# A change to a kernel

A Trainium2 kernel in raw Bass. Each change is traced through the code before it is run; then its result is given, and at the end why.

## The inputs

From the reference program:

~~~python
D_MODEL = 1024
BATCH = 1
SEQ = 256
DEPTH = 2
DEC_BATCH = 1
DEC_SEQ = 64
PAST_LEN = 256
CHUNK = 64
D_MIX = D_MODEL
CONV_DIM = D_MIX // 2
CONV_W = 3
GLA_HEADS = 4
GLA_DV = D_MIX - CONV_DIM
GLA_HEAD_V = GLA_DV // GLA_HEADS
GLA_HEAD_K = GLA_HEAD_V // 2
GLA_QK = GLA_HEADS * GLA_HEAD_K
GATE_RANK = 16
GATE_TEMP = 16.0
D_FF = 3584
N_EXPERTS = 8
TOP_K = 2
N_DENSE = (DEPTH + 1) // 2
N_MOE = DEPTH // 2
ALPHA = (2 * DEPTH) ** 0.25
BETA = (8 * DEPTH) ** -0.25
LN_EPS = 1e-5
IN_COLS = 3 * CONV_DIM + 2 * GLA_QK + 2 * GLA_DV + GATE_RANK
IN_SPLITS = (CONV_DIM, 2 * CONV_DIM, 3 * CONV_DIM, 3 * CONV_DIM + GLA_QK, 3 * CONV_DIM + 2 * GLA_QK,
             3 * CONV_DIM + 2 * GLA_QK + GLA_DV, 3 * CONV_DIM + 2 * GLA_QK + 2 * GLA_DV)
kernel_name = "hymba_conv_gla_deepnorm_stream_step"
_drawn_inputs = setup_inputs
def setup_inputs(seed: int = 0) -> dict:
    key = jax.random.key(seed)
    ks = jax.random.split(key, 24)
    f32 = jnp.float32
    def nrm(k, shape, scale):
        return jax.random.normal(k, shape, f32) * scale
    return {
        "x_prompt": nrm(ks[0], (BATCH, SEQ, D_MODEL), 1.0),
        "x_sample": nrm(ks[1], (DEC_BATCH, DEC_SEQ, D_MODEL), 1.0),
        "cache_conv": nrm(ks[2], (DEPTH, DEC_BATCH, CONV_W - 1, CONV_DIM), 1.0),
        "state_gla": nrm(ks[3], (DEPTH, DEC_BATCH, GLA_HEADS, GLA_HEAD_K, GLA_HEAD_V), 0.5),
        "ln_mix_g": 1.0 + nrm(ks[4], (DEPTH, D_MODEL), 0.02),
        "ln_mix_b": nrm(ks[5], (DEPTH, D_MODEL), 0.02),
        "w_in": nrm(ks[6], (DEPTH, D_MODEL, IN_COLS), D_MODEL ** -0.5),
        "w_alpha2": nrm(ks[7], (DEPTH, GATE_RANK, GLA_QK), GATE_RANK ** -0.5),
        "b_alpha": nrm(ks[8], (DEPTH, GLA_QK), 0.1),
        "conv_w": nrm(ks[9], (DEPTH, CONV_W, CONV_DIM), CONV_W ** -0.5),
        "gla_norm_g": 1.0 + nrm(ks[10], (DEPTH, GLA_HEAD_V), 0.02),
        "w_out": nrm(ks[11], (DEPTH, D_MIX, D_MODEL), BETA * D_MIX ** -0.5),
        "ln_ffn_g": 1.0 + nrm(ks[12], (DEPTH, D_MODEL), 0.02),
        "ln_ffn_b": nrm(ks[13], (DEPTH, D_MODEL), 0.02),
        "ffn_w_gate": nrm(ks[14], (N_DENSE, D_MODEL, D_FF), D_MODEL ** -0.5),
        "ffn_w_up": nrm(ks[15], (N_DENSE, D_MODEL, D_FF), D_MODEL ** -0.5),
        "ffn_w_down": nrm(ks[16], (N_DENSE, D_FF, D_MODEL), BETA * D_FF ** -0.5),
        "moe_router": nrm(ks[17], (N_MOE, D_MODEL, N_EXPERTS), D_MODEL ** -0.5),
        "moe_w_gate": nrm(ks[18], (N_MOE, N_EXPERTS, D_MODEL, D_FF), D_MODEL ** -0.5),
        "moe_w_up": nrm(ks[19], (N_MOE, N_EXPERTS, D_MODEL, D_FF), D_MODEL ** -0.5),
        "moe_w_down": nrm(ks[20], (N_MOE, N_EXPERTS, D_FF, D_MODEL), BETA * D_FF ** -0.5),
    }
def setup_inputs(seed=0):
    import zlib
    import numpy as np
    out = dict(_drawn_inputs(seed))
    spreads = {}
    factors = {'gla_norm_g': 6.596}
    for name, (base, spread) in spreads.items():
        noise = np.random.default_rng([zlib.crc32(name.encode()), seed]).standard_normal(out[name].shape)
        drawn = base * np.exp(spread * noise) if base else spread * noise
        out[name] = jnp.asarray(drawn.astype(out[name].dtype))
    for name, factor in factors.items():
        out[name] = (out[name] * factor).astype(out[name].dtype)
    return out
~~~

## The kernel

This version passes the check below. Parts that the changes do not touch are left out, as marked.

~~~python
from contextlib import ExitStack
import concourse.bass as bass
from concourse import mybir
F32 = mybir.dt.float32
F32R = mybir.dt.float32r
I32 = mybir.dt.int32
ALU = mybir.AluOpType
ACT = mybir.ActivationFunctionType
AXX = mybir.AxisListType.X
P = 128
UNIT = 2048
RAW = 6
# ... lines 13 to 16 left out
def hybrid_stream_step(nc, x_prompt, x_sample, cache_conv, state_gla, ln_mix_g, ln_mix_b, w_in, w_alpha2,
# ... lines 18 to 22 left out
    T = SEQ + DEC
# ... lines 24 to 31 left out
    KT = D // P
# ... lines 33 to 91 left out
    with ctx:
        def sb(name, shape, dt=F32):
            return ctx.enter_context(nc.sbuf_tensor(name, shape, dt))
        def sem(name):
            return ctx.enter_context(nc.semaphore(name))
# ... lines 97 to 103 left out
        before = sb("before", [P, P])
# ... lines 105 to 119 left out
        sq = u_mem[:, 0:3 * T].rearrange("p (t c) -> p t c", t=3)
# ... lines 121 to 219 left out
        qpos = sbl("qpos", [P, TT, E])
        over_n = sbl("over_n", [P, 2 * E])
        over_k = sbl("over_k", [P, 3])
        src_at = sbl("src_at", [P, SRC])
        src_on = sbl("src_on", [P, SRC])
        slot_of = sbl("slot_of", [P, ROOM, SRC])
        qsh = sbl("qsh", [P, TT, SRC])
        csh = sbl("csh", [P, TT, SRC])
        wide = sbl("wide", [P, TT * ROOM, SRC])
        q_tab = sbl("q_tab", [P, TT, SLOTS])
        g_tab = sbl("g_tab", [P, TT, SLOTS])
        row_of = sbl("row_of", [P, TT, SLOTS])
        row_in = sbl("row_in", [P, TT, SLOTS])
        row_at = sbl("row_at", [P, 3, TT])
        gate_at = sbl("gate_at", [P, 3, TT])
        in_6 = sbl("in_6", [P, TT])
        row_i = sbl("row_i", [P, 3, TT], I32)
        ctl_f = sbl("ctl_f", [P, 16])
        ctl = sbl("ctl", [1, 16], I32)
        rs_tok = sbl("rs_tok", [P, TT])
        acc_sum = sbl("acc_sum", [P, TT])
        ys_sums = sbl("ys_sums", [P, 4])
        ys_sum = sbl("ys_sum", [P, 1])
        sq_sums = sbl("sq_sums", [P, TT, 2])
        neg_mean = sbl("neg_mean", [P, TT])
        eps_1 = sbl("eps_1", [P, TT])
        pick_g = x[:, :, :].rearrange("p k t -> p (k t)")[:, 2 * D:2 * D + TT * P].rearrange("p (t s) -> p t s", t=TT)
        gb_rows = x[:, :, :].rearrange("p k t -> p (k t)")[:, 0:2 * D].rearrange("p (a d) -> p a d", a=2)
        lgT = hm[0:E, 0, 0:T]
        y_park = nc.dram_tensor("y_park", [SLOTS * P, D], F32).ap()
        ps = [ctx.enter_context(nc.psum_tensor(f"ps{b}", [P, 512], F32)) for b in range(8)]
        raw_landed = [sem(f"raw_landed{r}") for r in range(RAW)]
        hi_ready, lo_ready, unit_used = sem("hi_ready"), sem("lo_ready"), sem("unit_used")
        prm_landed, small_landed, state_landed, half_landed = (sem(n) for n in (
            "prm_landed", "small_landed", "state_landed", "half_landed"))
        x_landed = [[sem(f"x_landed{h}_{t}") for t in range(TT)] for h in range(2)]
        const_step, const_ready = sem("const_step"), sem("const_ready")
        lr_split = sem("lr_split")
        prm_turned, prm_ready, x_turned = sem("prm_turned"), sem("prm_ready"), sem("x_turned")
        x_ready, xh_ready, xl_ready = sem("x_ready"), sem("xh_ready"), sem("xl_ready")
        tile_done = sem("tile_done")
        summed, sq_summed, squared, mean_done, msq_done, mean_sq, var_step, ln_var, rstd_ready, centered, scaled = (
            sem(n) for n in ("summed", "sq_summed", "squared", "mean_done", "msq_done", "mean_sq", "var_step", "ln_var",
                             "rstd_ready", "centered", "scaled"))
        by_layer = lambda name: [sem(f"{name}{l}") for l in range(DEPTH)]
        proj_ready, lr_done, lr_ready, z_done, gate_act, gate_dve = (by_layer(n) for n in (
            "proj_ready", "lr_done", "lr_ready", "z_done", "gate_act", "gate_dve"))
        kd_turned, v_turned, kd_read, v_read, score_done, score_read = (by_layer(n) for n in (
            "kd_turned", "v_turned", "kd_read", "v_read", "score_done", "score_read"))
        ds_done, st_step, o_done, o_read, o_sq, ms_done, ms_act, og_step = (by_layer(n) for n in (
            "ds_done", "st_step", "o_done", "o_read", "o_sq", "ms_done", "ms_act", "og_step"))
        silu_done, cv_step, y_conv, rows_ready, rows_turned, rowsT_ready, yh_ready, yl_ready, r_ready = (
# ... lines 272 to 277 stand in the diff
            "ctl_ready"))
        pick_ready, xg_hi_ready, gb_landed = sem("pick_ready"), sem("xg_hi_ready"), sem("gb_landed")
        job_done, job_read, m_silu, m_hid, hT_hi_ready = (sem(n) for n in (
            "job_done", "job_read", "m_silu", "m_hid", "hT_hi_ready"))
        ys_ready, ys_done, ys_hi_ready, ys_lo_ready = (sem(n) for n in (
            "ys_ready", "ys_done", "ys_hi_ready", "ys_lo_ready"))
        y_parked, last_parked, rows_known, acc_ready, combined, acc_hi_ready, acc_lo_ready = (sem(n) for n in (
            "y_parked", "last_parked", "rows_known", "acc_ready", "combined", "acc_hi_ready",
            "acc_lo_ready"))
        y_fetched = [[sem(f"y_fetched{m}_{t}") for t in range(TT)] for m in range(2)]
        gT_hi_ready = sem("gT_hi_ready")
        r_tok, sum_ready, mean_tok, mean_ready, sq_tok, ln_tok, rs_ready, z_ready = (sem(n) for n in (
            "r_tok", "sum_ready", "mean_tok", "mean_ready", "sq_tok", "ln_tok", "rs_ready", "z_ready"))
        y_ready, y_stored, stored = sem("y_ready"), sem("y_stored"), sem("stored")
        def slot(t, n, ring, a):
            return t[:, (n % ring) * UNIT:(n % ring + 1) * UNIT].rearrange("p (a c) -> p a c", a=a)
        def flat(t, n, ring):
            return t[:, (n % ring) * UNIT:(n % ring + 1) * UNIT]
        def part(t, n, ring, h):
            return flat(t, n, ring)[:, UNIT // 2 * h:UNIT // 2 * h + UNIT // 2]
        def upto(n, i, per):
            return n if i is None else i * per + n
        ST_STEPS = 1 + PAIRS * (NCH - 1)
        LAYER_STORES = 2 + 2 * PAIRS
        GD_Q, GD_KD = 7, 8
        TD_IN, TD_OUT = [0, 68], [12, 80]
        TD_FFN, TD_CHUNK = 16, 7
        UNITS_OUT = 4
        BUSY = {"x lands": 5, "x tile": 2, "first unit": 1, "norm": 19, "logits": 9, "first gather": 5}
        RT_LOGITS, RT_SEL, RT_DIFF = 2, 11, 23
        XT_ORDER = [0, 2, 4, 1, 3, 5]
        XT_BANK = {0: 6, 2: 7, 4: 3, 1: 4, 3: 5, 5: 2}
        SMALL_LOADS = 4
        GATHERS = KT // 2
        OUT_BANKS = [(0, 1), (2, 3), (6, 7)]
# ... lines 313 to 318 stand in the diff
        def og_tile(k):
            if k >= CT:
                return og[:, k - CT, :]
            return proj[:, TCB[k // 2] + k % 2, :]
        def y_hi(k):
            return y_split[:, k - CT if k >= CT else 2 * CT + (k // 2) * 4 + k % 2, :]
        def y_lo(k):
            return y_split[:, k if k >= CT else 2 * CT + (k // 2) * 4 + 2 + k % 2, :]
        block = ctx.enter_context(nc.Block())
        @block.sync
        def _(sp):
            def load(n, src, a, i=None, per=0):
                if n >= RAW:
                    sp.wait_ge(lo_ready, upto(2 * (n - RAW + 1), i, 2 * per))
                sp.dma_start(slot(raw, n, RAW, a), src).then_inc(raw_landed[n % RAW], 16)
            def layer_units(l, between, loaded=0):
                for j, col in enumerate(IN_UNITS):
                    if j < loaded:
                        continue
                    if j in between:
                        between[j]()
                    load(U_IN[l] + j, w_in[l, :, col:col + 256].rearrange("(k p) c -> p k c", p=P), KT)
                for j in range(4):
                    load(U_OUT[l] + j, w_out[l, :, 256 * j:256 * j + 256].rearrange("(k p) c -> p k c", p=P), KT)
            def parameters():
                row = 0
                for v, rows_of in ((ln_mix_g, "l (k p) -> (l k) p"), (ln_mix_b, "l (k p) -> (l k) p"),
                                   (ln_ffn_g, "l (k p) -> (l k) p"), (ln_ffn_b, "l (k p) -> (l k) p"),
                                   (b_alpha, "l (k p) -> (l k) p"), (conv_w, "l i (k p) -> (l i k) p"),
                                   (gla_norm_g, "l p -> l p"), (cache_conv, "l b r (k p) -> (l b r k) p")):
                    src = v if v is gla_norm_g else v.rearrange(rows_of, p=P)
                    sp.dma_start(prow[row:row + src.shape[0], :], src).then_inc(prm_landed, 16)
                    row += src.shape[0]
                sp.dma_start(w_lr[:], w_in[:, :, AL:AL + RANK].rearrange("l (k p) r -> p l k r", p=P)
                              ).then_inc(small_landed, 16)
                for part in range(2):
                    sp.dma_start(w_a2[RANK * part:RANK * part + RANK, :, :], w_alpha2.rearrange("l r c -> r l c")
                                 ).then_inc(small_landed, 16)
                sp.dma_start(w_rt, moe_router[0].rearrange("(k p) e -> p k e", p=P)).then_inc(small_landed, 16)
            def given_states():
                for l in range(DEPTH):
                    for h in range(PAIRS):
                        sp.dma_start(given[:, l, h, :], state_gla[l, 0, 2 * h:2 * h + 2].rearrange(
                            "a k v -> (a k) v")).then_inc(state_landed, 16)
            for h, landed in enumerate((half_landed, raw_landed[0])):
                cols = slice(D // 2 * h, D // 2 * h + D // 2)
                for t in range(TT):
                    src = x_prompt[0, P * t:P * t + P, cols] if t < TT - 1 else x_sample[0, :, cols]
                    sp.dma_start(x_in[0:TOK[t], t, cols], src).then_inc(x_landed[h][t], 16)
                k = slice(KT // 2 * h, KT // 2 * h + KT // 2)
                src = w_in[0, P * k.start:P * k.stop, IN_UNITS[0]:IN_UNITS[0] + 256]
                sp.dma_start(slot(raw, 0, RAW, KT)[:, k, :], src.rearrange("(k p) c -> p k c", p=P)).then_inc(landed, 16)
# ... lines 371 to 401 left out
                with sp.Fori(BASE, pairs) as i:
                    e = [sp.value_load(ctl[0:1, bass.ds(i * 2 - (STATIC - a), 1)], min_val=0, max_val=E - 1)
                         for a in range(2)]
                    pair_units(i, e)
            pair_units(pairs, (E - 2, E - 1))
            for t in range(TT):
                for half in range(2):
                    cols = slice(D // 2 * half, D // 2 * half + D // 2)
                    sp.wait_ge(y_ready, 2 * t + half + 1)
                    dst = y_prompt[0, P * t:P * t + P, cols] if t < TT - 1 else y_sample[0, :, cols]
                    sp.dma_start(dst, y_out[0:TOK[t], t, cols]).then_inc(y_stored, 16)
            sp.wait_ge(y_stored, 16 * 2 * TT)
        @block.gpsimd
        def _(pool):
            done = 0
            def const(ins):
                nonlocal done
                done += 1
                ins.then_inc(const_step, 1)
                pool.wait_ge(const_step, done)
            const(pool.memset(ident[:], 0.0))
            const(pool.affine_select(out=ident[:], in_=ident[:], compare_op=ALU.not_equal, fill=1.0, base=0,
                                     pattern=[[-1, P]], channel_multiplier=1))
            const(pool.memset(mean_d[:], 1.0 / D))
            const(pool.memset(w_wide[:, KT * E:], 0.0))
            const(pool.memset(ones[:], 1.0))
            const(pool.memset(cst[:, 0:1], LN_EPS))
            const(pool.memset(cst[:, 1:2], 1.0))
            const(pool.memset(keep[:], 1.0))
            const(pool.memset(keep[:].rearrange("p (c t) -> p c t", t=CHUNK)[:, :, 0:1], 0.0))
            const(pool.affine_select(out=before[:], in_=ones[:], compare_op=ALU.is_gt, fill=0.0, base=0,
                                     pattern=[[1, P]], channel_multiplier=-1))
            const(pool.memset(lower_e[:], 1.0))
            const(pool.affine_select(out=lower_e[:], in_=lower_e[:], compare_op=ALU.is_gt, fill=0.0, base=0,
                                     pattern=[[1, E], [-1, E]], channel_multiplier=0))
            const(pool.iota(more_no[:], pattern=[[1, ROOM], [0, SRC]], base=0, channel_multiplier=0,
                            allow_small_or_imprecise_dtypes=True))
            const(pool.iota(exp_no[:, 0:2 * E].rearrange("p (j e) -> p j e", j=2), pattern=[[0, 2], [1, E]], base=0,
                            channel_multiplier=0, allow_small_or_imprecise_dtypes=True))
            const(pool.memset(exp_no[:, 2 * E:SRC], 0.0))
            const(pool.iota(item_no[:], pattern=[[P, SLOTS]], base=0, channel_multiplier=0,
                            allow_small_or_imprecise_dtypes=True))
            const(pool.iota(slot_no[:], pattern=[[1, P]], base=1, channel_multiplier=0,
                            allow_small_or_imprecise_dtypes=True))
            const(pool.memset(causal[:], 1))
            const(pool.affine_select(out=causal[:], in_=causal[:], compare_op=ALU.is_ge, fill=0.0, base=0,
                                     pattern=[[1, P]], channel_multiplier=-1))
            const(pool.memset(causal[0:CHUNK, CHUNK:P], 0))
            pool.memset(v_tok[CHUNK:P, TT - 1, :], 0.0).then_inc(const_ready, 1)
            def add_bias(stage, o_b, scale):
                for k in range(KT):
                    pool.wait_ge(xl_ready, KT * (stage + 1) + k + 1)
# ... lines 454 to 459 stand in the diff
                pool.wait_ge(rowsT_ready[l], 1)
                n = (CONV_W - 1) * CT
                store(cache_prompt[l, 0].rearrange("r (t p) -> (r t) p", p=P), rowsT[0:n, :])
                store(cache_sample[l, 0].rearrange("r (t p) -> (r t) p", p=P), rowsT[n:2 * n, :])
                pool.wait_ge(st_step[l], ST_STEPS)
                for h in range(PAIRS):
# ... lines 466 to 476 stand in the diff
                                         gT_lo[:, T:TT * P].bitcast(F32))):
                if n:
                    pool.wait_ge(cleared, n)
                pool.memset(rows_of, 0.0).then_inc(cleared, 1)
            pool.wait_ge(y_parked, 16)
            pool.wait_ge(ctl_ready, 1)
            pairs = pool.value_load(ctl[0:1, N_AT:N_AT + 1], min_val=BASE, max_val=BASE + MORE // 2)
            def park(i, a, parked):
                pool.wait_ge(ys_ready, upto(2 * a + 3, i, 4))
                row = pool.snap(i * (2 * P) + a * P)
                pool.dma_start(y_park[bass.ds(row, P), :], ys[:]).then_inc(parked, 16)
            def fetch(m, y):
                for t in range(TT):
                    n = TOK[t]
                    pool.indirect_dma_start(out=y[0:n, t, :], out_offset=None, in_=y_park[:, :],
                                            in_offset=bass.IndirectOffsetOnAxis(ap=row_i[0:n, m, t:t + 1], axis=0)
                                            ).then_inc(y_fetched[m][t], 16)
            with pool.Fori(0, pairs) as i:
                park(i, 0, y_parked)
                park(i, 1, y_parked)
                pool.wait_ge(y_parked, upto(48, i, 32))
            pool.wait_ge(rows_known, 1)
            fetch(0, y_1)
            park(pairs, 0, last_parked)
            pool.wait_ge(last_parked, 16)
            fetch(1, y_2)
            for t in range(TT):
                pool.wait_ge(y_fetched[1][t], 16)
            pool.wait_ge(stored, 16 * LAYER_STORES * DEPTH)
        @block.tensor
        def _(pe):
            def split_product(out, pairs, start, stop):
                for j, (wh, wl, hi, lo) in enumerate(pairs):
                    pe.matmul(out, wh, hi, start=start and j == 0, stop=False)
                    pe.matmul(out, wh, lo, start=False, stop=False)
                    mm = pe.matmul(out, wl, hi, start=False, stop=stop and j == len(pairs) - 1)
                return mm
            def two_tiles(n, wait_input, order=range(KT), hi=None, lo=None):
                for j, k in enumerate(order):
                    wait_input(j)
                    for half in range(2):
                        cols = slice(P * half, P * half + P)
                        pair = (slot(whi, n, SPLIT, KT)[:, k, cols], slot(wlo, n, SPLIT, KT)[:, k, cols],
                                hi(k) if hi else x_hi(k), lo(k) if lo else x_lo(k))
                        mm = split_product(ps[half][:, 0:T], [pair], j == 0, j == KT - 1)
                        if j == KT - 1:
                            mm.then_inc(unit_used, 2) if half else mm.then_inc(tile_done, 1)
            def x_hi(k):
                return xh[:, k, :]
            def x_lo(k):
                return xl[:, k, :]
            def by_tile(n, a, half, hi=x_hi, lo=x_lo):
# ... lines 529 to 557 left out
            def norm(stage, wait_last):
                idle = ps[0 if stage == 3 else 7]
                pe.wait_ge(summed, (KT - 1) * (stage + 1))
# ... lines 561 to 563 left out
                pe.wait_ge(squared, KT * (stage + 1))
                pe.matmul(ps[5][:, 0:T], mean_d[:], sq[:, (KT - 1) % 3, :], start=True, stop=False)
                pe.wait_ge(sq_summed, (KT - 1) * (stage + 1))
                pe.matmul(ps[5][:, 0:T], mean_d[:], sq_sum, start=False, stop=True).then_inc(msq_done, 1)
# ... lines 568 to 885 left out
                mm.then_inc(mean_tok, 1)
                pe.wait_ge(ys_lo_ready, 2)
                for t in range(TT):
                    newest(1, t)
            turned = {}
            mixer(0)
            dense_mixer()
            mixer(1)
            router()
            pair(0, PAIR, first=True)
            pe.wait_ge(ctl_ready, 1)
            pairs = pe.value_load(ctl[0:1, N_AT:N_AT + 1], min_val=BASE, max_val=BASE + MORE // 2)
            pair(1, PAIR)
            with pe.Fori(2, pairs) as i:
                pair(i, PAIR)
            pair(pairs, FINAL)
            combine()
        @block.scalar
        def _(act):
            def round_unit(n, i=None, per=0):
                act.wait_ge(raw_landed[n % RAW], upto(16 * (n // RAW + 1), i, 16 * (per // RAW)))
                if n < U_MOE:
                    if n >= SPLIT:
                        act.wait_ge(unit_used, upto(2 * (n - SPLIT + 1), i, 2 * per))
                    act.activation(flat(whi, n, SPLIT), flat(raw, n, RAW), ACT.Copy).then_inc(hi_ready, 2)
                    return
                for h in range(2):
                    act.wait_ge(unit_used, upto(2 * (n - SPLIT) + h + 1, i, 2 * per))
                    act.activation(part(whi, n, SPLIT, h), part(raw, n, RAW, h), ACT.Copy).then_inc(hi_ready, 1)
            def per_column(v, n):
                return prm[:, v + n:v + n + 1]
            act.preload_act_table_set(LOG_EXP)
            for h, landed in enumerate((half_landed, raw_landed[0])):
                for k in range(KT // 2 * h, KT // 2 * h + KT // 2):
                    act.wait_ge(x_turned, k + 1)
                    act.activation(xh[:, k, :], ps[X_BANK[k]][:, 0:T], ACT.Copy).then_inc(xh_ready, 1)
                act.wait_ge(landed, 16)
                act.activation(part(whi, 0, SPLIT, h), part(raw, 0, RAW, h), ACT.Copy).then_inc(hi_ready, 1)
            round_unit(1)
            act.wait_ge(small_landed, 16 * SMALL_LOADS)
            act.activation(w_parts[:, :, :, 0:RANK], w_lr, ACT.Copy).then_inc(lr_split, 1)
            def turned_hi(n):
                j = XT_ORDER[n]
                t, half = j // 2, j % 2
                act.wait_ge(xt_done, n + 1)
                act.activation(xt_hi[0:TOK[t], t, 512 * half:512 * half + 512], ps[XT_BANK[j]][0:TOK[t], :], ACT.Copy
                               ).then_inc(xth_ready, 1)
            def square(stage, k):
                if k > 2:
                    act.wait_ge(sq_summed, (KT - 1) * stage + k - 2)
                act.activation(sq[:, k % 3, :], x[:, k, :], ACT.Square).then_inc(squared, 1)
            def norm(stage, o_b, split):
# ... lines 938 to 943 stand in the diff
                act.activation(rstd[:], rstd[:], ACT.Exp, scale=-0.5).then_inc(rstd_ready, 1)
                if stage == 1:
                    round_unit(U_IN[1] + 1)
                if split:
                    for k in range(KT):
                        act.wait_ge(scaled, KT * stage + k + 1)
                        act.activation(xh[:, k, :], x[:, k, :], ACT.Identity,
                                       bias=per_column(o_b, KT * (stage // 2) + k)).then_inc(xh_ready, 1)
                    return
                for k in range(KT):
                    act.wait_ge(scaled, KT * stage + k + 1)
                    act.activation(x[:, k, :], x[:, k, :], ACT.Identity, bias=per_column(o_b, KT * (stage // 2) + k)
                                   ).then_inc(x_ready, 1)
                    if k >= KT - TT:
                        turned_hi(k - (KT - TT))
            def mixer(l):
                def low_rank():
                    if l == 0:
                        act.wait_ge(prm_turned, 1)
                        act.activation(prm[:], ps[5][:, 0:N_PRM], ACT.Copy).then_inc(prm_ready, 1)
                    act.wait_ge(lr_done[l], 1)
                    act.activation(lrT[:], ps[4][0:LRC, 0:T], ACT.Copy).then_inc(lr_ready[l], 1)
                def z():
                    if l == 0:
                        act.wait_ge(prm_ready, 1)
                    for h in range(PAIRS):
                        act.wait_ge(z_done[l], h + 1)
                        act.activation(ga[:, h, :], ps[5 + h][:, 0:T], ACT.Identity,
                                       bias=per_column(o_ba, PAIRS * l + h)).then_inc(gate_act[l], 1)
                def softplus():
                    act.wait_ge(gate_dve[l], 1)
                    act.activation(gc, gc, ACT.Exp, scale=-1.0).then_inc(gate_act[l], 1)
                    act.wait_ge(gate_act[l], 3)
                    act.activation(gc, gc, ACT.Ln, bias=cst[:, 1:2]).then_inc(gate_act[l], 1)
                def exps():
                    act.wait_ge(gate_dve[l], 4)
                    act.activation(ga[:], gb, ACT.Exp, scale=1.0 / GATE_TEMP).then_inc(gate_act[l], 1)
                    act.activation(gc, gb, ACT.Exp, scale=-1.0 / GATE_TEMP).then_inc(gate_act[l], 1)
                def exp_rest():
                    act.wait_ge(gate_dve[l], 7)
                    act.activation(gc, gc, ACT.Exp, scale=1.0 / GATE_TEMP).then_inc(gate_act[l], 1)
                def read_v():
                    for t in range(2):
                        act.wait_ge(v_turned[l], t + 1)
                        act.activation(v_tok[:, t, :], ps[6 + t][:], ACT.Copy).then_inc(v_read[l], 1)
                def read_v_sample():
                    act.wait_ge(v_turned[l], 3)
                    act.activation(v_tok[0:DEC, TT - 1, :], ps[6][0:DEC, :], ACT.Copy).then_inc(v_read[l], 1)
                def silu():
                    act.wait_ge(proj_ready[l], TG + VT)
                    act.activation(proj[:, TG:TG + VT, :], proj[:, TG:TG + VT, :], ACT.Silu).then_inc(silu_done[l], 1)
                def squares():
# ... lines 996 to 1009 left out
                def round_y(order):
                    def run():
                        for k in order:
# ... lines 1013 to 1016 left out
                            act.activation(y_hi(k), og_tile(k), ACT.Copy).then_inc(yh_ready[l], 1)
# ... lines 1018 to 1021 left out
                for u in range(12):
# ... lines 1023 to 1027 left out
                    for half in range(2):
# ... lines 1029 to 1032 left out
                        act.activation(proj[:, 2 * u + half, :], ps[(2 * u + half) % 4][:, 0:T], ACT.Copy
# ... lines 1034 to 1046 left out
                act.activation(rowsT[:], ps[6][0:2 * (CONV_W - 1) * CT, 0:P], ACT.Copy).then_inc(rowsT_ready[l], 1)
                norm(2 * l, o_mix_b, l == 0)
            def dense_mixer():
                def chunk(c, last=False):
                    for j in range(PER_CHUNK):
# ... lines 1052 to 1062 left out
                        elif j in (1, 3):
                            for half in range(2):
                                act.wait_ge(d_hid, upto(2 * q + half + 1, c, 4))
                                act.activation(hh[:, 2 * q + half, :], hid[:, half, :], ACT.Copy).then_inc(d_hh, 1)
# ... lines 1067 to 1076 left out
            def router():
                def kept(n):
# ... lines 1079 to 1081 left out
                    act.activation(acc[0:TOK[t], t, 512 * half:512 * half + 512], ps[XT_BANK[j]][0:TOK[t], :], ACT.Copy,
# ... lines 1083 to 1098 left out
                act.activation(ident_r[:], ident[:], ACT.Copy).then_inc(ys_ready, 1)
            def hi_of_pair(g, bank):
                act.activation(xg[:, 2 * g:2 * g + 2, 0, :], bank[:].rearrange("p (k s) -> p k s", k=2), ACT.Copy
                               ).then_inc(xg_hi_ready, 1)
            def pair(i, steps, first=False):
                last = steps is FINAL
                unit, job = 0, GATHERS
                for part, c, half in steps:
                    if part in ("gate", "up", "down"):
# ... lines 1108 to 1117 left out
                        if last and part == "up" and half and c >= PC - TT:
                            t = c - (PC - TT)
                            act.wait_ge(combined, TT + t + 1)
                            act.activation(acc_hi[:, t, :], acc[:, t, :], ACT.Copy).then_inc(acc_hi_ready, 1)
                        if part == "down" and half and c % FC == FC - 1:
                            a = c // FC
                            if last and a:
                                for d in range(2):
                                    act.wait_ge(ys_done, d + 1)
                                    act.activation(ys_hi[:, 512 * d:512 * d + 512], ps[4 + d][:], ACT.Copy,
# ... lines 1128 to 1131 left out
                            for d in range(2):
                                act.activation(ys[:, 512 * d:512 * d + 512], ps[4 + d][:], ACT.Copy
# ... lines 1134 to 1138 left out
                    if part == "T":
                        act.activation(hT_hi[:, c % 2, :, :].rearrange("p f s -> p (f s)"), bank[:], ACT.Copy
                                       ).then_inc(hT_hi_ready, 1)
                    elif part == "GT":
                        act.activation(gT_hi[:, 0:T], bank[:, 0:T], ACT.Copy).then_inc(gT_hi_ready, 1)
# ... lines 1144 to 1175 left out
        def _(dve):
            def rest_unit(n, i=None, per=0):
                if n < U_MOE:
                    dve.wait_ge(hi_ready, upto(2 * (n + 1), i, 2 * per))
                    dve.tensor_tensor(flat(wlo, n, SPLIT), flat(raw, n, RAW), flat(whi, n, SPLIT).bitcast(F32),
                                      ALU.subtract).then_inc(lo_ready, 2)
                    return
                for h in range(2):
                    dve.wait_ge(hi_ready, upto(2 * n + h + 1, i, 2 * per))
                    dve.tensor_tensor(part(wlo, n, SPLIT, h), part(raw, n, RAW, h), part(whi, n, SPLIT, h).bitcast(F32),
                                      ALU.subtract).then_inc(lo_ready, 1)
            def per_column(v, n):
                return prm[:, v + n:v + n + 1]
            dve.memset(score[:], 0.0).then_inc(d_added, KT)
            def rest(k):
                dve.wait_ge(xh_ready, k + 1)
                dve.tensor_tensor(xl[:, k, :], ps[X_BANK[k]][:, 0:T], xh[:, k, :].bitcast(F32), ALU.subtract
                                  ).then_inc(xl_ready, 1)
            def whole(k):
                dve.wait_ge(xh_ready, k + 1)
                dve.tensor_copy(x[:, k, :], ps[X_BANK[k]][:, 0:T]).then_inc(x_ready, 1)
            def rest_of_first(h):
                dve.wait_ge(hi_ready, h + 1)
                dve.tensor_tensor(part(wlo, 0, SPLIT, h), part(raw, 0, RAW, h), part(whi, 0, SPLIT, h).bitcast(F32),
                                  ALU.subtract).then_inc(lo_ready, 1)
            for k in range(KT // 2):
                rest(k)
            whole(0)
            whole(1)
            rest_of_first(0)
            for k in range(KT // 2, KT):
                rest(k)
            rest_of_first(1)
            for k in (4, 5, 2, 3, 6, 7):
                whole(k)
            rest_unit(1)
            dve.memset(w_split[:, DEPTH * KT * LRC:].bitcast(F32), 0.0)
            dve.wait_ge(lr_split, 1)
            dve.tensor_tensor(w_parts[:, :, :, RANK:LRC], w_lr, w_parts[:, :, :, 0:RANK].bitcast(F32), ALU.subtract
                              ).then_inc(lr_split, 1)
            def add_to_sums(stage, k):
                if k < KT - 1:
                    if k:
                        dve.wait_ge(summed, (KT - 1) * stage + k)
                        dve.tensor_tensor(rstd[:], rstd[:], x[:, k, :], ALU.add).then_inc(summed, 1)
                    else:
                        dve.tensor_copy(rstd[:], x[:, k, :]).then_inc(summed, 1)
            def add_to_squares(stage, k):
                dve.wait_ge(squared, KT * stage + k + 1)
                if k:
                    dve.wait_ge(sq_summed, (KT - 1) * stage + k)
                    dve.tensor_tensor(sq_sum, sq_sum, sq[:, k % 3, :], ALU.add).then_inc(sq_summed, 1)
                else:
                    dve.tensor_copy(sq_sum, sq[:, k, :]).then_inc(sq_summed, 1)
            def norm(stage, o_g, o_b, split):
                dve.wait_ge(msq_done, stage + 1)
                dve.wait_ge(mean_sq, stage + 1)
                dve.scalar_tensor_tensor(out=sq[:, 2, :], in0=sq[:, 0, :], scalar=-1.0, in1=ps[5][:, 0:T], op0=ALU.mult,
                                         op1=ALU.add).then_inc(var_step, 1)
                dve.wait_ge(var_step, 2 * stage + 1)
# ... lines 1236 to 1241 stand in the diff
                def rest(k):
                    dve.wait_ge(xh_ready, KT * (stage + 1) + k + 1)
                    dve.scalar_tensor_tensor(out=xl[:, k, :], in0=x[:, k, :],
                                             scalar=per_column(o_b, KT * (stage // 2) + k),
# ... lines 1246 to 1254 stand in the diff
                    if split and k > 1:
                        rest(k - 2)
                if split:
                    rest(KT - 2)
                    rest(KT - 1)
            def mixer(l):
                def absolute():
                    dve.wait_ge(gate_act[l], PAIRS)
                    dve.scalar_tensor_tensor(out=gc, in0=ga[:], scalar=-1.0, in1=ga[:], op0=ALU.mult, op1=ALU.max
                                             ).then_inc(gate_dve[l], 1)
                def log_gates():
                    dve.wait_ge(gate_act[l], 4)
                    dve.scalar_tensor_tensor(out=ga[:], in0=ga[:], scalar=0.0, in1=gc, op0=ALU.min,
                                             op1=ALU.subtract).then_inc(gate_dve[l], 1)
                    dve.wait_ge(gate_dve[l], 2)
                    for h in range(PAIRS):
                        dve.tensor_tensor_scan(gb[:, h, :], keep[:], ga[:, h, :], 0.0, ALU.mult, ALU.add
                                               ).then_inc(gate_dve[l], 1)
                def gated_qk():
                    dve.wait_ge(gate_act[l], 6)
                    dve.wait_ge(proj_ready[l], TK + PAIRS)
                    q, k = proj[:, TQ:TQ + PAIRS, :], proj[:, TK:TK + PAIRS, :]
                    dve.scalar_tensor_tensor(out=q, in0=q, scalar=DK ** -0.5, in1=ga[:], op0=ALU.mult, op1=ALU.mult
                                             ).then_inc(gate_dve[l], 1)
                    dve.tensor_tensor(kg[:], k, gc, ALU.mult).then_inc(gate_dve[l], 1)
                    dve.wait_ge(gate_dve[l], 6)
                    b = gb.rearrange("p h (c t) -> p h c t", t=CHUNK)
                    dve.tensor_tensor(gc.rearrange("p h (c t) -> p h c t", t=CHUNK),
                                      b[:, :, :, CHUNK - 1:CHUNK].to_broadcast([P, PAIRS, NCH, CHUNK]), b,
                                      ALU.subtract).then_inc(gate_dve[l], 1)
                def kd():
                    dve.wait_ge(gate_act[l], 7)
                    k = proj[:, TK:TK + PAIRS, :]
                    dve.tensor_tensor(k, k, gc, ALU.mult).then_inc(gate_dve[l], 1)
                def read_kd():
                    dve.wait_ge(kd_turned[l], 1)
                    dve.tensor_copy(kd_tok[:, 0:512], ps[4][:]).then_inc(kd_read[l], 1)
                    dve.wait_ge(kd_turned[l], 2)
                    dve.tensor_copy(kd_tok[0:DEC, 512:768], ps[5][0:DEC, 0:256]).then_inc(kd_read[l], 1)
                def mask_scores():
                    for par in range(2):
                        dve.wait_ge(score_done[l], par + 1)
                        for t in range(2):
                            mm = dve.copy_predicated(
                                score[:, t, par::2, :], causal[:].unsqueeze(1).to_broadcast([P, 2, P]),
                                ps[4 + par][:, 256 * t:256 * t + 256].rearrange("p (h i) -> p h i", h=2))
                        mm.then_inc(score_read[l], 1)
                def state_chain():
                    for par in range(2):
                        dve.wait_ge(score_done[l], 3 + par)
                        dve.copy_predicated(
                            score[0:DEC, TT - 1, par::2, 0:CHUNK],
# ... lines 1307 to 1393 left out
                def rest_y(places):
                    def run():
                        for j in places:
                            k = Y_ORDER[j]
                            dve.wait_ge(yh_ready[l], j + 1)
                            dve.tensor_tensor(y_lo(k), og_tile(k), y_hi(k).bitcast(F32), ALU.subtract
# ... lines 1400 to 1433 left out
            def dense_mixer():
                def chunk(c, last=False):
                    for j in range(PER_CHUNK):
# ... lines 1437 to 1439 left out
                        if j in (1, 3):
# ... lines 1441 to 1449 left out
                            for half in range(2):
                                dve.wait_ge(d_hh, upto(2 * q + half + 1, c, 4))
                                dve.tensor_tensor(hl[:, 2 * q + half, :], hid[:, half, :],
                                                  hh[:, 2 * q + half, :].bitcast(F32), ALU.subtract).then_inc(d_hl, 1)
# ... lines 1454 to 1475 left out
            def router():
                n = 0
                def xt_rest(first, end):
                    for m in range(first, end):
# ... lines 1480 to 1483 left out
                        dve.tensor_tensor(xt_lo[0:TOK[t], t, cols], ps[XT_BANK[j]][0:TOK[t], :],
                                          xt_hi[0:TOK[t], t, cols].bitcast(F32), ALU.subtract).then_inc(xtl_ready, 1)
# ... lines 1486 to 1535 left out
                step(dve.tensor_tensor(top[:, 2, :], top[:, 1, :], top[:, 0, :], ALU.subtract))
# ... lines 1537 to 1591 left out
            def lo_of_pair(g, bank):
                dve.tensor_tensor(xg[:, 2 * g:2 * g + 2, 1, :], bank[:].rearrange("p (k s) -> p k s", k=2),
                                  xg[:, 2 * g:2 * g + 2, 0, :].bitcast(F32), ALU.subtract).then_inc(job_read, 1)
# ... lines 1595 to 1599 left out
            def rows_of_tokens(c, step):
# ... lines 1601 to 1613 left out
                elif c == 1:
# ... lines 1615 to 1618 left out
                    step(dve.tensor_tensor(row_1, row_1, row_2, ALU.subtract))
                    step(dve.tensor_tensor(row_in[:], row_of[:], row_2.unsqueeze(2).to_broadcast(full), ALU.is_equal))
                    step(dve.tensor_tensor(row_in[:], row_in[:], g_tab[:], ALU.mult))
                elif c == 2:
                    step(dve.tensor_reduce(gate_2, row_in[:], AXX, ALU.add))
                    step(dve.tensor_reduce(gate_1, g_tab[:], AXX, ALU.add))
                    step(dve.tensor_tensor(gate_1, gate_1, gate_2, ALU.subtract))
# ... lines 1626 to 1649 left out
            def pair(i, steps, step, first=False):
                last = steps is FINAL
                unit, job, turns = 0, GATHERS, 0
                for part, c, half in steps:
                    if part in ("gate", "up", "down"):
# ... lines 1655 to 1658 left out
                        if part == "up" and half:
# ... lines 1660 to 1673 left out
                            if last and c >= PC - TT:
                                t = c - (PC - TT)
                                dve.wait_ge(acc_hi_ready, t + 1)
                                dve.tensor_tensor(acc_lo[:, t, :], acc[:, t, :], acc_hi[:, t, :].bitcast(F32), ALU.subtract
# ... lines 1678 to 1681 left out
                    if part == "T":
                        turns += 1
                        dve.wait_ge(hT_hi_ready, upto(turns, i, PC))
                        dve.tensor_tensor(hT_lo[:, c % 2, :, :].rearrange("p f s -> p (f s)"), bank[:],
                                          hT_hi[:, c % 2, :, :].rearrange("p f s -> p (f s)").bitcast(F32), ALU.subtract
                                          ).then_inc(job_read, 1)
                    elif part == "GT":
                        dve.wait_ge(gT_hi_ready, 1)
                        dve.tensor_tensor(gT_lo[:, 0:T], bank[:, 0:T], gT_hi[:, 0:T].bitcast(F32), ALU.subtract
# ... lines 1691 to 1694 left out
            def final_norm():
                halves = [slice(512 * d, 512 * d + 512) for d in range(2)]
                for d, cols in enumerate(halves):
                    dve.wait_ge(ys_hi_ready, d + 1)
                    dve.scalar_tensor_tensor(out=ys_lo[:, cols], in0=ps[4 + d][:], scalar=1.0,
                                             in1=ys_hi[:, cols].bitcast(F32), op0=ALU.mult, op1=ALU.subtract,
# ... lines 1701 to 1765 left out
~~~

## The check

Each version is built for the chip and then run in the instruction-level simulator with its race detector on. The run must end, and the outputs must be finite and agree with the reference within bounds. A version can fail by a data race, a semaphore race, a deadlock, NaN or inf, wrong values, a read of memory that it has not written, or a refusal by the build. The simulator fills memory that was never written with NaN and refuses most reads of bytes that still belong to an earlier tile. The race detector takes semaphore waits and drains, with what follows from them, as order. Queue order serves between TensorE's matmuls and transposes, except in the row-tile case below; on another engine it does not order a compute instruction's write after an earlier compute instruction's read, whatever the distance. It also counts as data races, when nothing orders them, two engines on one PSUM bank and 32-partition quadrant, reads included; two matmuls from different row tiles of one tiling mode into one bank and quadrant; and two Pool instructions in which different Q7 cores both read or both write the same 16 partitions, the cores being counted from each operand's start partition. A wait on an engine's compute instruction covers its earlier compute instructions. Most reads of SBUF or PSUM bytes last written under another tensor's name are refused, padding included.

## Change 1, to the kernel above

~~~diff
--- before.py
+++ after.py
@@ -272,6 +272,7 @@
             by_layer(n) for n in ("silu_done", "cv_step", "y_conv", "rows_ready", "rows_turned", "rowsT_ready",
                                   "yh_ready", "yl_ready", "r_ready"))
         d_silu, d_hid, d_hh, d_hl, d_added = (sem(n) for n in ("d_silu", "d_hid", "d_hh", "d_hl", "d_added"))
+        mean_copied, centered_late = sem("mean_copied"), sem("centered_late")
         lg_turned, cleared = sem("lg_turned"), sem("cleared")
         lg_done, xt_done, xth_ready, xtl_ready, rt_step, rt_exp, pos_done, ctl_ready = (sem(n) for n in (
             "lg_done", "xt_done", "xth_ready", "xtl_ready", "rt_step", "rt_exp", "pos_done",
@@ -313,6 +314,7 @@
         N_AT = 4
         Y_ORDER = [4, 5, 6, 7, 0, 1, 2, 3]
         HEAD = 3
+        OWN = 5
         FIRST_OUT = 4
         X_EARLY = 6
         X_BANK = [4, 5, 6, 7, 2, 3, 4, 5]
@@ -454,6 +456,10 @@
                     at = o_b + KT * (stage // 2) + k
                     pool.tensor_scalar(x[:, k, :], x[:, k, :], prm[:, at:at + 1], scale, ALU.add, ALU.mult
                                        ).then_inc(x_ready, 1)
+            def late_centers(stage):
+                pool.wait_ge(mean_copied, stage + 1)
+                for k in range(OWN, KT):
+                    pool.tensor_tensor(x[:, k, :], x[:, k, :], sq[:, 1, :], ALU.subtract).then_inc(centered_late, 1)
             def store(dst, src):
                 pool.dma_start(dst, src).then_inc(stored, 16)
             for l in range(DEPTH):
@@ -466,11 +472,16 @@
                     store(state_prompt[l, 0, 2 * h:2 * h + 2].rearrange("a k v -> (a k) v"), state[:, h, LAST, :])
                     store(state_sample[l, 0, 2 * h:2 * h + 2].rearrange("a k v -> (a k) v"), state[:, h, S_NEW, :])
                 if l == 0:
+                    late_centers(0)
                     add_bias(0, o_mix_b, ALPHA)
                     fill = STATIC * P
                     pool.dma_start(y_park[fill:SLOTS * P, :], ffn_w_down[0, 0:SLOTS * P - fill, :]
                                    ).then_inc(y_parked, 16)
+                    late_centers(1)
                     add_bias(1, o_ffn_b, 1.0)
+                else:
+                    late_centers(2)
+                    pool.wait_ge(centered_late, 3 * (KT - OWN))
             pool.wait_ge(unit_used, 2 * (U_OUT[1] + UNITS_OUT))
             for n, rows_of in enumerate((xt_hi[TOK[2]:P, 2, :].bitcast(F32), xt_lo[TOK[2]:P, 2, :].bitcast(F32),
                                          acc[TOK[2]:P, 2, :], gT_hi[:, T:TT * P].bitcast(F32),
@@ -938,6 +949,8 @@
                 act.wait_ge(mean_done, stage + 1)
                 act.wait_ge(sq_summed, (KT - 1) * (stage + 1))
                 act.activation(sq[:, 0, :], ps[4][:, 0:T], ACT.Square).then_inc(mean_sq, 1)
+                act.wait_ge(msq_done, stage + 1)
+                act.activation(sq[:, 1, :], ps[4][:, 0:T], ACT.Copy).then_inc(mean_copied, 1)
                 act.wait_ge(var_step, 2 * stage + 2)
                 act.activation(rstd[:], sq[:, 2, :], ACT.Ln, bias=cst[:, 0:1]).then_inc(ln_var, 1)
                 act.wait_ge(ln_var, stage + 1)
@@ -1236,6 +1249,7 @@
                 dve.tensor_scalar(sq[:, 2, :], sq[:, 2, :], 0.0, None, ALU.max).then_inc(var_step, 1)
                 def center(k):
                     dve.tensor_tensor(x[:, k, :], x[:, k, :], ps[4][:, 0:T], ALU.subtract).then_inc(centered, 1)
+                dve.wait_ge(mean_copied, stage + 1)
                 for k in range(HEAD):
                     center(k)
                 dve.wait_ge(rstd_ready, stage + 1)
@@ -1246,9 +1260,12 @@
                                              in1=xh[:, k, :].bitcast(F32), op0=ALU.add, op1=ALU.subtract
                                              ).then_inc(xl_ready, 1)
                 for k in range(KT):
-                    if k + HEAD < KT:
+                    if k + HEAD < OWN:
                         center(k + HEAD)
-                    dve.wait_ge(centered, KT * stage + k + 1)
+                    if k < OWN:
+                        dve.wait_ge(centered, OWN * stage + k + 1)
+                    else:
+                        dve.wait_ge(centered_late, (KT - OWN) * stage + k - OWN + 1)
                     dve.scalar_tensor_tensor(out=x[:, k, :], in0=x[:, k, :],
                                              scalar=per_column(o_g, KT * (stage // 2) + k), in1=rstd[:],
                                              op0=ALU.mult, op1=ALU.mult).then_inc(scaled, 1)
~~~

### Trace

1. Hunks in order.
 - New semaphores `mean_copied` and `centered_late`.
 - New constant `OWN = 5`.
 - Pool gains `late_centers(stage)`. It waits on `mean_copied`, then subtracts `sq[:, 1, :]` from `x[:, k, :]` for k = 5, 6, 7, with one `centered_late` each.
 - Pool calls it for stages 0, 1 and 2. After stage 2 it waits for `centered_late` at 3 * 3 = 9.
 - ACT `norm` gains a wait on `msq_done` and a Copy of `ps[4][:, 0:T]` into `sq[:, 1, :]`.
 - DVE `norm` waits on `mean_copied` before its first center.
 - DVE centers only k < 5. It waits on `centered` at OWN * stage + k + 1, or on `centered_late` for k >= 5.

2. Are the new operands legal? T = 256 + 64 = 320, TT = 3, KT = 8. Pool's operands are `x` and `sq`, where `sq` is `u_mem[:, 0:3 * T]`, made with `.rearrange`; both are SBUF. GpSimd cannot touch PSUM (the Trainium skill, PSUM page). That makes the copy necessary, and Pool never names `ps[4]`. The ACT copy reads 320 fp32 of one bank and writes SBUF. As for dtype, `mean_d` is memset without a bitcast, while rounded tensors such as `xt_hi` get `.bitcast(F32)`. DVE reads `sq[:, 0, :]` directly. The printed uses therefore treat `sq` as plain fp32, and the mean is not rounded. Pool's operands start at the same partition, so each core keeps its own 16 partitions.

3. Does the copy overwrite live squares in `sq[:, 1, :]`? Squares go to k % 3, so slot 1 holds k = 1, 4, 7.
 - DVE reads k = 1 and 4 in `add_to_squares`. ACT has waited `sq_summed` >= 7 * (stage + 1), which is all seven additions.
 - PE reads k = 7 through `sq[:, (KT - 1) % 3, :]`. The later matmul increments `msq_done`, and the new ACT wait requires stage + 1. A wait on that matmul covers the earlier one.
 - ACT's own write of square 7 precedes PE's read through `squared`, so the chain holds the write-after-write as well.
 - DVE meanwhile uses slots 0 and 2.

4. Do two engines meet on a PSUM bank? ACT reads `ps[4]` twice: the Square giving `mean_sq`, then the Copy. DVE's first instruction reads `ps[5]`, a different bank. DVE's reads of `ps[4]` come in `center`, after `dve.wait_ge(mean_copied, stage + 1)`, so the Copy has completed. Without that wait the Copy could have met `center(0)`. PE wrote `ps[4]` before `mean_done`. On later PE writes into bank 4: the last DVE center, k = 4, is now issued in trip k = 1, earlier than before. The ACT copy ends before any center. A PE user behind a normalised x value from x[1] on is behind both through `scaled`, since DVE issues center(3) before scale 0 and center(4) before scale 1. The one center after scale 0 corresponds to five centers after it in the old code (k = 3 before, 4 to 7 after), so the exposure shrinks. PE's lines around the norm are partly left out.

5. DVE loop by hand, stage 0. HEAD = 3 gives centers 0, 1, 2.
 - k = 0: center(3), wait `centered` >= 1.
 - k = 1: center(4), wait >= 2.
 - k = 2: 5 < 5 is false, no center, wait >= 3.
 - k = 4: wait >= 5, all five centers.
 - k = 5: wait `centered_late` >= 0 + 5 - 5 + 1 = 1; k = 7: >= 3.

 Stage 1 asks for `centered` 6 to 10 and `centered_late` 4 to 6. Stage 2 asks for 11 to 15 and 7 to 9. Five and three increments a stage meet these exactly. Each k in 0..7 is centered once, with no gap at the border. Both semaphores have a single incrementing engine, and each stage's last DVE waits consume the full totals before the next stage's increments begin.

6. Is Pool's in-place write of x[5..7] ordered after every earlier access?
 - ACT's squares: `mean_copied` is an ACT instruction later in that queue, so waiting on it covers them.
 - DVE's residual writes and `add_to_sums` reads: PE waits `summed` >= 7 * (stage + 1), ACT waits `mean_done`, and also `sq_summed`, which covers DVE work before the seventh addition. For x[7], DVE has no sum; its value was needed by ACT's square 7, which that chain includes.
 - PE's direct read of the last x tile for the mean: the PE lines are partly left out, but `msq_done` and `mean_done` are both awaited, and later PE completion covers earlier matmuls.
 - Pool's own `add_bias(0)` writes before `late_centers(1)`: `x_ready` feeds the dense residual, whose lines are left out. The stage-1 squares need its result.

7. After Pool's write, who touches x[k]? DVE scales x[5] only after `centered_late`, and ACT's Identity waits on `scaled`. In split stages Pool's `add_bias` waits `xl_ready` >= 8 * (stage + 1) + k + 1, which follows DVE's `rest(k)`, itself after ACT and after the scale. Pool's late center to Pool's bias add is therefore a chain through three engines, not mere queue order.

8. When is `sq[:, 1, :]` reused? Pool's last read is center 7. DVE waits for it before scale 7, and ACT waits `scaled` >= KT * stage + 8 at the end of its norm. ACT's next `square(stage, 1)`, and DVE writes into `u_mem` for the next phase, come later on those queues, so they are ordered behind the read. Other uses of `u_mem` are left out; one depending on normalised x has the same cover.

9. Could the cross-engine waits form a cycle? ACT needs PE's `msq_done`, which needs only sums and squares. DVE increments `var_step` twice before it waits on `mean_copied`, and ACT increments `mean_copied` before it waits on `var_step`. That is no loop. DVE's wait on `rstd_ready` follows ACT's Ln and Exp, which need nothing from a center.

10. Is Pool free when its centers are due? For layer 0 it waits `rowsT_ready[0]` and `st_step[0]`, which belong to the mixer; ACT's rowsT copy is issued just before `norm(2 * l, ...)`. Then comes `late_centers(0)`, ahead of `add_bias(0)`, whose `xl_ready` for k = 5 needs it. The reverse order would hang. Next are `late_centers(1)` and `add_bias(1)`, again in the right order. For layer 1, `late_centers(2)` precedes the `unit_used` wait and every routing wait. Three calls match stages 0, 1 and 2; the final normalisation is the separate token-wise `final_norm`. The wait at 9 is met by 3 * 3 increments.

11. Does another wait use the old `centered` count of KT per stage? None is printed outside DVE's `norm`. A wait in a left-out line would be the one way to a hang, and nothing printed points to it.

12. Weighing. The arithmetic is unchanged: x minus the same mean, copied at fp32. The riskiest new access is ACT's overwrite of `sq[:, 1, :]`, which PE reads as square 7; `act.wait_ge(msq_done, stage + 1)` closes it. The next is the shared read of bank 4, closed by `dve.wait_ge(mean_copied, stage + 1)`. The forecast is that this version passes.

Verdict before the run: it passes the check (chance of passing: 90 in 100).

### Result

The version passed the check. It also gave the right result on a Trainium2 chip.

## Why change 1 passed

A near version failed with a data race:

~~~text
RaceCondition: Serialization hazard (Pool instruction with Q7 core 4 writing SBUF partitions 64-79 then Pool instruction with Q7 core 0 writing SBUF partitions 64-79): the earlier instruction is Pool instruction #64 and engine Pool is only synchronized with Pool instructions through #55 when the current instruction issues; two Q7 cores both reading, or both writing, the same 16 SBUF partitions at the same time can corrupt data and hang the Pool engine (seen on trn2 hardware). Make the Pool engine wait for the earlier instruction's completion before it issues the current one.
Earlier instruction:
[cut]
~~~

From that version to this one:

~~~diff
--- before.py
+++ after.py
@@ -482,4 +482,5 @@
                 else:
                     late_centers(2)
+                    pool.wait_ge(centered_late, 3 * (KT - OWN))
             pool.wait_ge(unit_used, 2 * (U_OUT[1] + UNITS_OUT))
             for n, rows_of in enumerate((xt_hi[TOK[2]:P, 2, :].bitcast(F32), xt_lo[TOK[2]:P, 2, :].bitcast(F32),
~~~

The place closest to breaking is where Pool goes from `late_centers(2)` to its padding memsets. The centers work on `x[:, k, :]` from partition 0, so Q7 core 4 writes partitions 64-79. The first memset, on `xt_hi[TOK[2]:P, 2, :]`, starts at partition 64 (`TOK[2]` is 64), and Q7 cores are counted from the operand's start, so core 0 writes 64-79.

The rule comes from the check and the message. The GPSIMD page supports it: consecutive Pool instructions are no barrier between Q7 cores.

`pool.wait_ge(centered_late, 3 * (KT - OWN))` waits for 9, the full total of three stages of three increments, so every center has completed. Without it the near version has only `pool.wait_ge(unit_used, ...)` there, which counts the weight units TensorE has used, up to layer 1's output projection, and says nothing of the stage-2 centers that follow that projection. Its message names core 4, then core 0, both writing 64-79, with Pool synchronized only through #55 against #64. The message is cut before the operands; the pair is likely a stage-2 center and the first memset.

Before change 1, Pool's last compute there was `add_bias(1, ...)`, whose results layer 1 consumed in its residual adds, which ACT awaits through `r_ready[1]` before the rowsT copy, so Pool's wait on `rowsT_ready[1]` likely covered it.

The trace in hindsight. The forecast was right. Steps 3 to 5 decided it: they close the overwrite of `sq[:, 1, :]`, bank 4 and the counts. Step 4 is false where it says "five centers after it in the old code": centers 4 to 7 are four. Step 10 counts the wait at 9 as met but never asks what it protects, and step 2 checks the partition split of the centers only; the memsets from partition 64 were not examined, so step 12 misses the riskiest neighbour. Steps 4, 6, 8 and 11 rested partly on left-out lines. The pass settles their doubts for the simulator, and the separate chip run gave the right result.

To carry over. When compute instructions are added to the Pool queue, compare their operands' start partitions with those of the next Pool instructions; where different Q7 cores write the same 16 partitions, look for a wait that covers the earlier instruction's completion.
